# A change to a kernel

A Trainium2 kernel in raw Bass. Each change is traced through the code before it is run; then its result is given, and at the end why.

## The inputs

From the reference program:

~~~python
D_MODEL = 1024
BATCH = 1
SEQ = 512
DEPTH = 2
HEAD_DIM = 64
N_GROUP_HEADS = 4
GROUP_WIDTH = N_GROUP_HEADS * HEAD_DIM
MIX_WIDTH = 4 * GROUP_WIDTH
MLA_Q_RANK = 256
MLA_KV_RANK = 128
MLA_NOPE = 64
MLA_ROPE = 32
MLA_V = 64
SWA_KV_HEADS = 2
SWA_WINDOW = 128
IDX_HEADS = 8
IDX_DIM = 32
DSA_TOPK = 256
FOX_HEADS = 4
D_FF = 4 * D_MODEL
ROPE_THETA = 10000.0
Q_BLOCK = 128
EPS = 1e-6
IN_SPLITS = (
    MLA_Q_RANK, MLA_KV_RANK, MLA_ROPE,
    GROUP_WIDTH, SWA_KV_HEADS * HEAD_DIM, SWA_KV_HEADS * HEAD_DIM,
    GROUP_WIDTH, GROUP_WIDTH, GROUP_WIDTH, IDX_HEADS * IDX_DIM, IDX_DIM, IDX_HEADS,
    GROUP_WIDTH, GROUP_WIDTH, GROUP_WIDTH, FOX_HEADS,
)
IN_WIDTH = sum(IN_SPLITS)
DEPTH_2 = 1
HEADS_PER_GROUP = 8
ATTN_GROUPS = ((128, 1), (512, 4), (2048, 16))
N_GROUPS = len(ATTN_GROUPS)
N_ATTN_HEADS = N_GROUPS * HEADS_PER_GROUP
ATTN_WIDTH = HEADS_PER_GROUP * HEAD_DIM
QKV_WIDTH = N_GROUPS * 3 * ATTN_WIDTH
BLOCK = 128
POOL_WINDOWS = (2, 4, 8, 16)
def setup_inputs(seed=0):
    out = dict(first_inputs(seed))
    for name, value in second_inputs(seed + 1).items():
        if name != "x":
            out[name + "_2"] = value
    return out
def setup_inputs(seed=0):
    import zlib
    import numpy as np
    out = dict(_drawn_inputs(seed))
    spreads = {}
    factors = {'mla_q_norm': 8.0,
     'mla_kv_norm': 6.039,
     'swa_sinks': 8.0,
     'fox_b_f': 2.867,
     'norm_g_2': 3.683,
     'b_ada_2': 8.0,
     'pool_scale_2': 3.308}
    for name, (base, spread) in spreads.items():
        noise = np.random.default_rng([zlib.crc32(name.encode()), seed]).standard_normal(out[name].shape)
        drawn = base * np.exp(spread * noise) if base else spread * noise
        out[name] = __import__('jax').numpy.asarray(drawn.astype(out[name].dtype))
    for name, factor in factors.items():
        out[name] = (out[name] * factor).astype(out[name].dtype)
    return out
~~~

## The kernel

This version passes the check below. Parts that the changes do not touch are left out, as marked.

~~~python
from contextlib import ExitStack
import itertools
import math
import numpy as np
import concourse.bass as bass
from concourse import mybir
F32 = mybir.dt.float32
F32R = mybir.dt.float32r
BF16 = mybir.dt.bfloat16
ALU = mybir.AluOpType
ACT = mybir.ActivationFunctionType
AX = mybir.AxisListType
P = 128
D_MODEL = 1024
SEQ = 512
DEPTH = 2
TT = SEQ // P
KT = D_MODEL // P
D_FF = 4 * D_MODEL
EPS = 1e-6
TOP_K = 128
# ... lines 22 to 25 left out
ROUNDS = TOP_K // 8
# ... lines 27 to 39 left out
HALF_K = KT // 2
# ... lines 41 to 50 left out
LAYER_UNITS = TT * LAYER_JOBS
LAYER_PIECES = 2 * LAYER_JOBS
TR_NORM1 = 0
TR_IDX = TR_NORM1 + KT
TR_NORM2 = TR_IDX + 3
LAYER_TR = TR_NORM2 + KT
PAIRS = [(g, hp) for g in "DAC" for hp in range(2)]
ITEMS = [(p, TT - 1 - n if p == len(PAIRS) - 1 else n) for p in range(len(PAIRS)) for n in range(TT)]
NI = len(ITEMS)
def qk_units(p):
    return 2 if PAIRS[p][0] == "C" else 4
def next_qk(i):
    p = ITEMS[min(i, NI - 1)][0] + 1
    if i % TT not in (1, 2) or p == len(PAIRS):
        return p, ()
    return p, range(2) if i % TT == 1 else range(2, qk_units(p))
def number_turns():
    qk = {(0, n): n for n in range(qk_units(0))}
    at, pt = qk_units(0), {}
    for i in range(NI + 1):
# ... lines 71 to 79 left out
QK_NO, PT_NO, LAYER_TURNS = number_turns()
HALF_TURNS = LAYER_TURNS // 2
MIX_ORDER = (0, 1, 2, 3, 4, 6, 7, 5)
MID_HIGH = {6: slice(0, 2), 8: slice(2, 4)}
# ... lines 84 to 89 left out
SIDE = ([("L",)] + [("U", t) for t in range(TT)] + [("K",)]
        + [("P", hp, qt) for hp in range(2) for qt in range(TT)] + [("F",), ("M",)])
NS = len(SIDE)
AT = {item: n for n, item in enumerate(SIDE)}
NB = 2 * TT
def units(n):
    return {"L": ("st", "s"), "U": ("s", "s"), "K": ("st", "s"), "P": ("to", "t"), "F": ("s", ""), "M": ("s", "s")}[SIDE[n][0]]
def number_units(odd):
    at = {}
    for n in range(NS + 1):
        if n and "t" in units(n - 1)[odd]:
            at[n - 1, "t"] = len(at)
        if n < NS and "s" in units(n)[odd]:
            at[n, "s"] = len(at)
        if n and "o" in units(n - 1)[odd]:
            at[n - 1, "o"] = len(at)
    return at
EVEN, ODD = number_units(0), number_units(1)
EVENS, ODDS = len(EVEN), len(ODD)
SCORE = {n: i for i, n in enumerate(n for n in range(NS) if SIDE[n][0] == "P")}
def last_unit(table, n):
    return max(table.get((n, w), -1) for w in "sto")
def continues(n):
    return n < NS or "t" in units(n - 1)[0]
def side_steps(first, end):
    return sum(continues(n) + (n > 0 and SIDE[n - 1][0] == "P") for n in range(first, end))
def spread(first, end, count):
    return {pos: (pos - first + 1) * count // (end - first) - (pos - first) * count // (end - first)
            for pos in range(first, end)}
HOSTED = {JOB_IDX: {}, JOB_A: {18: 3, 21: 1, 25: 1, 29: 1},
          JOB_B: {1: 1, 6: 1, 11: 1, **spread(12, 32, side_steps(0, AT["K",]))},
          JOB_C: spread(14, 32, side_steps(AT["K",], AT["K",] + 3)),
          JOB_D: spread(0, 32, side_steps(AT["K",] + 3, AT["K",] + 6)),
# ... lines 123 to 130 stand in the diff
    inv = (np.float32(1.0) / np.power(np.float32(10000.0), np.arange(half, dtype=np.float32) * np.float32(2.0)
                                      / np.float32(dim)).astype(np.float32)).astype(np.float32)
    ang = (np.arange(SEQ, dtype=np.float32)[:, None] * inv[None, :]).astype(np.float32).astype(np.float64)
    tab = np.stack([np.cos(ang), np.sin(ang)]).astype(np.float32)
    return np.ascontiguousarray(tab.reshape(2, TT, P, half).transpose(2, 0, 1, 3))
def mask_tables():
    i, j = np.arange(P)[:, None], np.arange(P)[None, :]
    before = np.where(j > i, 0.0, NEG)
    causal = np.where(j <= i, 0.0, NEG)
    upto = np.where(i <= j, 1.0, 0.0)
    return np.concatenate([before, causal, upto, np.ones((P, P)), np.eye(P)], axis=1).astype(np.float32)
B2_GROUPS = (1, 2, 0)
B2_WINDOW = ((128, 1), (512, 4), (2048, 16))
B2_H = 8
B2_HEADS = B2_H * len(B2_WINDOW)
STRIDE = 4
NUM_BUCKETS = 32
SKEW = 3 * P
PACK = B2_H * HD + 2 * B2_H
POOL_WINDOWS = (2, 4, 8, 16)
PAD = 16
D_ATTN = B2_H * HD
COL_QKV = 0
COL_Z = 3 * 3 * D_ATTN
COL_U = COL_Z + D_ATTN
COL_ZP = COL_U + 512
# ... lines 157 to 163 left out
ADA_TILES = KT // FFN_GROUPS
# ... lines 165 to 172 left out
assert TOTAL_PIECES % RAW_SLOTS == 0
# ... lines 174 to 182 left out
def item_base(g):
    return sum(len(ITEMS2[x]) for x in B2_GROUPS[:B2_GROUPS.index(g)])
TR2_NORM = TR0
TR2_Z = TR2_NORM + KT
NI2 = sum(len(x) for x in ITEMS2.values())
# ... lines 188 to 215 left out
def loads_upto(c):
    parts = [len(PROJ_PARTS[x // 2]) if x // 2 < PROJ_JOBS else 1 for x in range(c + 1) if x % RAW_SLOTS == c % RAW_SLOTS]
    return 16 * sum(parts)
# ... lines 219 to 222 left out
assert FIRST_GROUP_PIECE % RAW_SLOTS == 0
HI_PER_LAYER = 3 * KT
# ... lines 225 to 244 left out
def build(nc, A, out):
    ctx = ExitStack()
    with ctx:
        def sem(name):
            return ctx.enter_context(nc.semaphore(name))
# ... lines 250 to 267 left out
        gain1, gain2 = base.place("gain1", [P, KT]), base.place("gain2", [P, KT])
# ... lines 269 to 275 left out
        c_col = base.place("c_col", [P, KT])
# ... lines 277 to 281 left out
        h_hi, h_lo = room.place("h_hi", [P, KT, SEQ], F32R), room.place("h_lo", [P, KT, SEQ], F32R)
# ... lines 283 to 287 left out
        assert room.at <= free_at
# ... lines 289 to 296 left out
        assert early.at <= room.at
# ... lines 298 to 304 left out
        assert early.at <= room.at
# ... lines 306 to 317 left out
        assert late.at <= free_at + 4 * TT * IDX_W
# ... lines 319 to 323 left out
        assert room.at <= nc.sbuf_top
        room = Room(nc, xn_at)
        junk = room.place("junk", [P, TT, D_MODEL])
        u_hi, u_lo = room.place("u_hi", [P, KT, SEQ], F32R), room.place("u_lo", [P, KT, SEQ], F32R)
# ... lines 328 to 358 left out
        assert ada_end <= last_at
        room = Room(nc, last_at)
        gate_row, gain_row = room.place("gate_row", [P, D_MODEL]), room.place("gain_row", [P, D_MODEL])
        mod_b, mod = room.place("mod_b", [P, 2 * KT]), room.place("mod", [P, 2 * KT])
        norm_col, pool_gain = room.place("norm_col", [P, KT]), room.place("pool_gain", [P, 4])
# ... lines 364 to 369 left out
        G = ctx.enter_context(nc.psum_tensor("G", [P, 4, 512], F32))
        S = ctx.enter_context(nc.psum_tensor("S", [P, 4, 512], F32))
# ... lines 372 to 381 left out
        turn_filled, even_drained, odd_drained = (
            sem(n) for n in ("turn_filled", "even_drained", "odd_drained"))
# ... lines 384 to 389 left out
        o_filled, o_drained = sem("o_filled"), sem("o_drained")
# ... lines 391 to 394 left out
        hi_ready = sem("hi_ready")
        mix_split = sem("mix_split")
# ... lines 397 to 473 left out
        def block_of(job):
            return {QKV + 9: 0, QKV + 10: 4}.get(job, job % 5)
# ... lines 476 to 487 left out
        def second_squares(act, half):
            at = slice(512 * half, 512 * half + 512)
# ... lines 490 to 497 left out
        def second_scalar(act, last_piece):
            def ahead(job, half):
# ... lines 500 to 508 left out
                act.activation(w_hi[:, c % SPLIT_SLOTS], raw[:, c % RAW_SLOTS], ACT.Copy).then_inc(high_ready, 1)
# ... lines 510 to 513 left out
            for k in range(KT):
# ... lines 515 to 519 left out
                act.activation(h_full[:, k % 2, :], S[:, k % 4, :], ACT.Identity, scale=mod[:, KT + k:KT + k + 1],
# ... lines 521 to 533 left out
            def take_odd(g, i):
# ... lines 535 to 537 left out
                act.activation(own(g, by_tile(g, prob2[:, it % 2, 1, :]), blocks),
                               own(g, by_tile(g, S[:, 2 * (it % 2) + 1, :]), blocks), ACT.Copy).then_inc(odd2_taken, 1)
# ... lines 540 to 555 left out
            def host2(job):
                dst = far if job == Z_JOB else qkv[:, 4 * block_of(job):4 * block_of(job) + 4]
                for pos in range(32):
                    if pos == 15:
                        ahead(job, 0)
                    if pos >= 16 and pos % 4 == 3:
                        t = pos // 4 - TT
                        if t == 0 and job in put_out:
                            act.wait_ge(o_drained, OV0 + put_out[job] + PAIR_CREDIT)
                        act.wait_ge(bank_filled, unit2(job) + t + 1)
                        to, bank = dst[:, t, :], G[:, t, :]
# ... lines 567 to 569 left out
                        act.activation(to, bank, ACT.Copy).then_inc(bank_drained, 1)
                    for _ in range(HOSTED2[job].get(pos, 0)):
# ... lines 572 to 578 left out
            act.wait_ge(o_drained, OV0 + NI2 + PAIR_CREDIT)
# ... lines 580 to 582 left out
            for n in range(4):
# ... lines 584 to 586 left out
                for t in range(TT):
                    act.wait_ge(bank_filled, unit2(GATE_JOBS + n) + t + 1)
                    act.activation(gates[n][:, t, :], G[:, t, :], ACT.Sigmoid).then_inc(bank_drained, 1)
# ... lines 590 to 593 left out
            for j in range(2):
                at = slice(512 * j, 512 * j + 512)
# ... lines 596 to 602 left out
        def second_vector(dve, step, root, normal_rows):
            def mean_square(t):
                dve.wait_ge(half_squared, 4 * TT + TT + t + 1)
                one = slice(t, t + 1)
                step.done(dve.tensor_tensor(sumsq[:, one], halves[:, 0, 0, one], halves[:, 1, 0, one], ALU.add))
                dve.tensor_scalar(var[:, one], sumsq[:, one], 1.0 / D_MODEL, EPS, ALU.mult, ALU.add).then_inc(var_ready, 1)
            def scaled_row(t):
                dve.wait_ge(std_ready, DEPTH + 1 + t + 1)
                one = slice(t, t + 1)
# ... lines 612 to 623 left out
            for t in range(TT):
                dve.tensor_scalar(xn2[:, t, :], xn2[:, t, :], rstd2[:, 0, t:t + 1], None, ALU.mult).then_inc(xn2_ready, 1)
                if t == 0:
                    dve.wait_ge(mod_filled, 1)
                    step.done(dve.tensor_tensor(mod[:], S[:, 3, 0:2 * KT], mod_b[:], ALU.add))
                    dve.scalar_tensor_tensor(mod[:, KT:2 * KT], mod[:, KT:2 * KT], 1.0, norm_col[:], ALU.add,
                                             ALU.mult).then_inc(mod_ready, 1)
            for k in range(KT):
                if k == HALF_K:
                    dve.wait_ge(mod_filled, 2)
                    for n in range(2):
                        at = slice(512 * n, 512 * n + 512)
                        ins = dve.tensor_tensor(gate_row[:, at], G[:, 2 + n, :], gate_row[:, at], ALU.add)
# ... lines 637 to 641 left out
            def row_maxima(g, i):
# ... lines 643 to 645 left out
                for e in range(2):
                    table = bias_far[:, g - 1] if g else bias_near[:]
                    heads = slice(2 * tile0 + e, 2 * (tile0 + tiles) + e - 1, 2)
# ... lines 649 to 654 left out
                for e in range(2):
                    heads = slice(2 * tile0 + e, 2 * (tile0 + tiles) + e - 1, 2)
# ... lines 657 to 659 left out
                heads = slice(2 * tile0, 2 * (tile0 + tiles))
# ... lines 661 to 668 left out
            def take_output(g, i):
                it = item_base(g) + i
                _, m, tile0, tiles, _ = ITEMS2[g][i]
                dve.wait_ge(o_filled, OV0 + it + 1)
                n = 2 * HD * tiles
                rows = sum_b if g == 2 else sum_a
                dve.tensor_copy(rows[:, m, 2 * HD * tile0:2 * HD * tile0 + n], S[:, 2 * (it % 2), 0:n]).then_inc(o_drained, 1)
            ov, om, od = slice(0, D_ATTN), slice(D_ATTN, D_ATTN + B2_H), slice(D_ATTN + B2_H, PACK)
# ... lines 677 to 705 left out
            for gn, g in enumerate(B2_GROUPS):
                for before, now in host_order(g):
# ... lines 708 to 711 left out
                    if before is not None:
                        if g == 0 and before == 0:
                            dve.wait_ge(pack_saved, 16)
                        take_output(g, before)
                dve.wait_ge(o_drained, OV0 + item_base(g) + len(ITEMS2[g]) + PAIR_CREDIT)
# ... lines 717 to 760 left out
            for e in range(2):
                for t in range(TT):
                    a = gates[e][:, t, :]
                    dve.wait_ge(bank_filled, unit2(BRANCH + e) + t + 1)
                    dve.tensor_tensor(a, a, G[:, t, :], ALU.mult).then_inc(bank_drained, 1)
                for t in range(TT):
                    a, b = gates[e][:, t, :], gates[2 + e][:, t, :]
                    dve.wait_ge(bank_filled, unit2(BRANCH + e) + TT + t + 1)
                    dve.tensor_tensor(b, b, G[:, t, :], ALU.mult).then_inc(bank_drained, 1)
# ... lines 770 to 772 left out
            for j in range(2):
                for t in range(TT):
                    dve.wait_ge(bank_filled, unit2(OUT2 + j) + t + 1)
                    n, at = t % 2, slice(512 * j, 512 * j + 512)
                    tmp = win[:, n, PAD:]
                    dve.tensor_tensor(tmp, G[:, t, :], gate_row[:, at], ALU.mult).then_inc(bank_drained, 1)
# ... lines 779 to 788 left out
        def second_tensor(pe, three, product, in_rows, in_columns, turn):
# ... lines 790 to 794 left out
            for k in range(2 * KT):
# ... lines 796 to 807 left out
            for n in range(2):
                at = slice(2 * D_MODEL + 512 * n, 2 * D_MODEL + 512 * n + 512)
                ins = pe.matmul(G[:, 2 + n, :], ones, ada_sum[:, at], start=True, stop=True)
# ... lines 811 to 818 left out
            def give_scores(g, i):
                it = item_base(g) + i
                _, m, tile0, tiles, blocks = ITEMS2[g][i]
                if it >= 2:
                    pe.wait_ge(o_drained, OV0 + it - 1 + PAIR_CREDIT)
                q = slice(P * m, P * m + P)
                k = q if g else slice(P * (m + 1 - blocks), P * m + P)
                queries, keys, _ = places(g)
                for n in range(tiles):
                    for e in range(2):
                        at = slice(HD * e, HD * e + HD)
# ... lines 830 to 842 left out
            def give_output(g, i):
# ... lines 844 to 857 left out
                ins.then_inc(o_filled, 1)
# ... lines 859 to 871 left out
            def host2(job):
                def step2(pos):
                    for _ in range(HOSTED2[job].get(pos, 0)):
# ... lines 875 to 886 left out
            def mixing(pos):
                if pos % 3 == 1 and pos // 3 < 4:
                    k = pos // 3
                    if k == 0:
                        pe.wait_ge(o_drained, OV0 + NI2 + PAIR_CREDIT)
# ... lines 892 to 906 left out
            for e in range(2):
                for half, (hi, lo) in enumerate(((at_hi, at_lo), (pt_hi, pt_lo))):
                    pe.wait_ge(low_ready, piece2(BRANCH + e) + half + 1 + RAW_SLOTS)
                    for t in range(TT):
                        unit = unit2(BRANCH + e) + TT * half + t
                        pe.wait_ge(bank_drained, unit + 1)
                        for k in range(4):
                            ins = three(G[:, t, :], w_hi[:, half, k, P * t:P * t + P], w_lo[:, half, k, P * t:P * t + P],
# ... lines 915 to 919 left out
        def head_rows(p, what, e, t):
            g, hp = PAIRS[p]
            if g == "D":
                return (fox_q if what == "q" else fox_k)[:, t, 2 * hp + e, :]
            if g == "A":
                return (mla_q if what == "q" else mla_k)[:, t, 2 * hp + e, :]
            at = P * hp + (0 if what == "q" else 2 * P)
            return rows_c[:, t, at:at + P]
        def head_width(p):
            return {"D": FOX_K, "A": MLA_QK, "C": P}[PAIRS[p][0]]
        def qk_places(p):
            if PAIRS[p][0] in "DA":
                return [("q", 0, 0), ("q", 1, 1), ("k", 0, 2), ("k", 1, 3)]
            return [("q", 0, 0), ("k", 0, 2)]
        def score_scale(p):
            return (MLA_QK if PAIRS[p][0] == "A" else HD) ** -0.5
        def key_tiles(i):
            return list(range(ITEMS[i][1] + 1))
        def window_tiles(n):
            qt = SIDE[n][2]
            return list(range(max(qt - 1, 0), qt + 1))
        def bank(n, odd):
            return S[:, 2 * (n % 2) + odd, :]
        def mixed(g, n):
            return {"D": mixT_da, "A": mixT_da, "B": mixT_bc, "C": mixT_bc}[g][:, n + (2 if g in "AC" else 0), :]
        def output_bank(i):
            return [G[HD * e:HD * e + HD, 2 + i % 2, 0:P] for e in range(2)]
        def select_at(qt):
            at = sum(n + 1 for n in range(1, qt)) * P
            return select[:, at:at + (qt + 1) * P]
        def chosen(qt):
            at = 2 * sum(n + 1 for n in range(1, qt)) * P
            return select[:].bitcast(BF16)[:, at:at + (qt + 1) * P]
        @block.sync
        def _(sp):
            def cols(w, l, half, c0, c1, k0=0):
                rows = slice((k0 + half * HALF_K) * P, (k0 + (half + 1) * HALF_K) * P)
# ... lines 957 to 963 left out
            for l in range(DEPTH):
# ... lines 965 to 1012 left out
                def group_loads(g):
                    for c in range(2 * GROUP_JOBS):
                        job, half, slot = c // 2, c % 2, c % RAW_SLOTS
                        slot_free(number + (g * (2 * GROUP_JOBS) + (FIRST_GROUP_PIECE + c + 1)))
                        n0, kh = 512 * (job % 2), slice(half * HALF_K, (half + 1) * HALF_K)
# ... lines 1018 to 1024 left out
                        if c == 4 and l == DEPTH - 1:
                            sp.wait_ge(ada_free, g + 1)
                            rows = slice(ADA_TILES * g * P, ADA_TILES * (g + 1) * P)
# ... lines 1028 to 1039 left out
        def _(pool):
# ... lines 1041 to 1043 left out
            def split_low(number, c):
                pool.wait_ge(high_ready, number + 1)
                for k in range(0, HALF_K, 2):
                    part = slice(k, k + 2)
# ... lines 1048 to 1061 left out
            for l in range(DEPTH):
# ... lines 1063 to 1065 left out
                for i in range(NI):
# ... lines 1067 to 1078 left out
        def _(act):
            def split_high(c, loads, jobs_before):
# ... lines 1081 to 1085 left out
                act.activation(w_hi[:, c % SPLIT_SLOTS], raw[:, c % RAW_SLOTS], ACT.Copy).then_inc(high_ready, 1)
# ... lines 1087 to 1095 left out
            def high_T(gain, tr, first=0, end=KT):
                for k in range(first, end):
                    act.wait_ge(tr_filled, tr + (k + 1))
                    scale = 1.0 if gain is None else gain[:, k:k + 1]
                    act.activation(h_hi[:, k, :], S[:, k % 4, :], ACT.Copy, scale=scale).then_inc(hi_ready, 1)
# ... lines 1101 to 1103 left out
            act.activation(junk[:, 0, 0:KT], gain1[:], ACT.Copy).then_inc(tables_warm, 1)
            act.wait_ge(tables_warm, 1)
            act.wait_ge(slots_cleared, 1)
            def first_high(c):
                act.wait_ge(raw_loaded[c], 16)
                act.activation(w_hi[:, c], raw[:, c], ACT.Copy).then_inc(high_ready, 1)
            for l in range(DEPTH):
                unit, tr, jobs = l * LAYER_UNITS, l * LAYER_TR, l * LAYER_JOBS
                item0, turns, score0 = l * NI, l * LAYER_TURNS, l * LAYER_SC + NB
# ... lines 1113 to 1118 left out
                def rows_out(job, t, parts):
# ... lines 1120 to 1122 left out
                    if job == JOB_A:
                        for n, (at, width) in enumerate(((0, 256), (256, 128))):
                            junk_at = (3 - n) * P * TT * n + width * t
                            act.activation(squares[:].rearrange("p k n -> p (k n)")[:, junk_at:junk_at + width],
                                           G[:, t, at:at + width], ACT.Square, scale=rstd[:, t:t + 1],
                                           accum_out=m_sumsq[:, TT * n + t:TT * n + t + 1]).then_inc(m_sumsq_ready, 1)
                    for dst, src in parts:
                        ins = act.activation(dst, src, ACT.Copy, scale=rstd[:, t:t + 1])
                    ins.then_inc(bank_drained, 1)
                def rows_parts(job, t):
                    if job == JOB_D:
                        return [(dst[:, t, :, 0:HD], G[:, t, at:at + 256].rearrange("p (h d) -> p h d", h=HEADS))
                                for dst, at in ((fox_q, 0), (fox_k, 256))]
                    rows = {JOB_IDX: rows_idx, JOB_B: rows_b, JOB_A: rows_a, JOB_V: rows_v, JOB_C: rows_c}[job]
                    return [(rows[:, t, :], G[:, t, 0:PROJ_N[job]])]
# ... lines 1138 to 1144 left out
                def side():
# ... lines 1146 to 1153 left out
                    for n in range(NS + 1):
                        if n and "t" in units(n - 1)[1]:
                            act.wait_ge(side_odd, odds + (ODD[n - 1, "t"] + 1))
                            width = P * len(window_tiles(n - 1))
                            act.activation(prob_b[(n - 1) % 2][1][:, 0:width], bank(n - 1, 1)[:, 0:width], ACT.Copy
                                           ).then_inc(odd_taken, 1)
                        if n < NS:
                            start(n)
                        if n == AT["L",]:
# ... lines 1163 to 1167 left out
                def start(n):
# ... lines 1169 to 1175 left out
                    if kind == "K":
                        ins = act.activation(qkT_b[:, 1, :], bank(n, 1), ACT.Copy)
                    elif kind == "L":
                        ins = act.activation(cqT[:, 1, :], bank(n, 1), ACT.Copy, scale=q_gain[:, 1:2])
                    elif kind == "U":
# ... lines 1181 to 1186 left out
                        act.activation(mla_k[:, t, :, 0:HD], kv[:, :, 0:HD], ACT.Copy, scale=factor)
                        ins = act.activation(mla_v[:, t, :].rearrange("p (h d) -> p h d", h=HEADS), kv[:, :, HD:2 * HD],
                                             ACT.Copy, scale=factor)
                    else:
                        ins = act.activation(mixT_bc[:, 1, :], bank(n, 1), ACT.Copy)
                    ins.then_inc(odd_taken, 1)
                def window_exponentials(n):
                    hp = SIDE[n][1]
                    width = P * len(window_tiles(n))
                    act.wait_ge(neg_max_ready, l * LAYER_SC + (SCORE[n] + 1))
                    for e in range(2):
                        h = hp + 2 * e
# ... lines 1199 to 1204 left out
                def host(job):
                    for pos in range(32):
# ... lines 1207 to 1210 left out
                        for _ in range(HOSTED[job].get(pos, 0)):
# ... lines 1212 to 1215 left out
                if l == 0:
# ... lines 1217 to 1219 left out
                    high_T(gain1, tr + TR_NORM1, HALF_K, KT)
# ... lines 1221 to 1223 left out
                    high_T(gain1, tr + TR_NORM1)
                act.wait_ge(params_loaded, l * 80 + 80)
                square_sums(junk, lambda t: act.wait_ge(bank_drained, unit + (UNITS_CREDIT + t + 1 - TT)))
                square_roots(l)
                for job in (JOB_IDX, JOB_A, JOB_B, JOB_C, JOB_D, JOB_V):
                    host(job)
                def exponentials(i):
                    p, qt = ITEMS[i]
                    width = P * len(key_tiles(i))
                    act.wait_ge(neg_max_ready, score0 + (i + 1))
                    if i >= 2:
                        act.wait_ge(turn_filled, turns + (PT_NO[i - 2, 1] + 1))
                    for e in range(2):
                        ins = act.activation(prob[:, i % 2, e, 0:width], S[:, 2 * (i % 2) + e, 0:width], ACT.Exp,
                                             bias=neg_max[:, i % 2, e:e + 1], accum_out=row_sum[:, i % 4, e:e + 1])
                    ins.then_inc(score_drained, 1)
                def take_qk(p, units_now):
                    for n in units_now:
                        m, (what, _, at), no = head_width(p), qk_places(p)[n], QK_NO[p, n]
                        if no % 2:
                            act.wait_ge(turn_filled, turns + (no + 1))
                            act.activation(qkT[0:m, p % 2, at, :], G[0:m, no if no < 4 else 1, :], ACT.Copy,
                                           scale=score_scale(p) if what == "q" else 1.0).then_inc(odd_drained, 1)
                def take_probs(i):
                    width = P * len(key_tiles(i))
                    act.wait_ge(turn_filled, turns + (PT_NO[i, 1] + 1))
# ... lines 1250 to 1255 stand in the diff
                    act.wait_ge(bank_filled, (jobs + PROJ_JOBS) * TT)
                    ins = act.activation(w_hi[:, c % SPLIT_SLOTS, part], raw[:, c % RAW_SLOTS, part], ACT.Copy)
                    if part.stop == HALF_K:
                        ins.then_inc(high_ready, 1)
                def high_mix(k):
                    act.activation(h_hi[:, k, :], mixed("ABCD"[k // 2], k % 2), ACT.Copy).then_inc(hi_ready, 1)
                take_qk(0, range(qk_units(0)))
                next(steps)
                exponentials(0)
                for i in range(NI + 1):
                    take_qk(*next_qk(i))
                    if i + 1 < NI:
# ... lines 1268 to 1273 stand in the diff
                        if k == 0:
                            act.wait_ge(o_drained, item0 + (4 * TT + PAIR_CREDIT))
                            act.wait_ge(even_taken, evens + EVENS)
                        high_mix(k)
# ... lines 1278 to 1283 stand in the diff
                ahead(OUT_JOB, 1)
                ahead(OUT_JOB + 1, 0)
                high_T(gain2, tr + TR_NORM2, 0, HALF_K)
                ahead(OUT_JOB + 1, 1)
                high_T(gain2, tr + TR_NORM2, HALF_K, KT)
                square_sums(junk, lambda t: act.wait_ge(
                    bank_drained, unit + (TT * (OUT_JOB + 1) + t + 1 + UNITS_CREDIT)))
                def group(g, last):
                    unit_g = unit + g * (TT * GROUP_JOBS)
                    hidden = l * LAYER_HIDDEN + g * HIDDEN_UNITS
                    jobs_g = jobs + g * GROUP_JOBS
                    def ahead_g(job, half):
                        c = 2 * (job + 1) + half
                        s = c % RAW_SLOTS
                        if job + 1 < GROUP_JOBS:
                            upto = LOADS_TO_GROUPS[s] + 16 * (c // RAW_SLOTS + 1)
                            split_high(c, l * LAYER_LOADS[s] + (g * GROUP_LOADS + upto), jobs_g + (FFN_JOB + job + 1))
                        else:
                            upto = LOADS_TO_GROUPS[s] + GROUP_LOADS + 16
                            split_high(c, l * LAYER_LOADS[s] + (g * GROUP_LOADS + upto), jobs_g + (FFN_JOB + job + 1))
                    for job in range(2):
                        ahead_g(job, 0)
                        for t in range(TT):
                            n = TT * job + t
                            act.wait_ge(bank_filled, unit_g + (TT * (FFN_JOB + job) + t + 1))
                            act.wait_ge(hidden_split, hidden + (n + 1))
                            act.activation(relu[:, n % 2, :], G[:, t, :], ACT.Relu).then_inc(bank_drained, 1)
# ... lines 1311 to 1331 left out
        def _(dve):
# ... lines 1333 to 1335 left out
            for s in (tr_drained, even_drained, odd_drained, small_drained, score_drained, o_drained, hidden_split):
# ... lines 1337 to 1355 left out
            def low_T(gain, hi_no, first=0, end=KT):
# ... lines 1357 to 1370 left out
                step.done(dve.tensor_tensor(x2, x2, cos, ALU.mult))
                dve.tensor_tensor(x1, x1, a, ALU.subtract)
                step.done(dve.tensor_tensor(x2, x2, b, ALU.add))
            dve.wait_ge(ident_loaded, 16)
            dve.tensor_copy(ident_few[:], ident)
            for l in range(DEPTH):
                unit, tr, item0, score0 = l * LAYER_UNITS, l * LAYER_TR, l * NI, l * LAYER_SC + NB
                turns, evens = l * LAYER_TURNS, l * EVENS
                def stored(job):
                    dve.wait_ge(bank_drained, unit + (TT * (job + 1) + UNITS_CREDIT))
                dve.wait_ge(gain1_loaded, l * 16 + 16)
                low_T(gain1, l * HI_PER_LAYER)
                dve.wait_ge(params_loaded, l * 80 + 80)
                if l == 0:
                    dve.wait_ge(const_loaded, 48)
                    dve.tensor_copy(window_few[:], window)
                inverse_norms(l * 2, l)
                dve.engine_nop().then_inc(rstd_ready, 1)
                if l == 0:
                    dve.memset(rel_row[NUM_BUCKETS:NUM_BUCKETS + 1, :], NEG).then_inc(rel_ready, 1)
                    dve.wait_ge(line_filled, 1)
                    dve.tensor_copy(line[0:B2_H], S[0:B2_H, 0:3, 0:SKEW]).then_inc(line_ready, 1)
                def top_round(qt, n):
                    left = work[:, 0:P * (qt + 1)]
                    src = left if n else select_at(qt)
                    step.done(dve.max(top8[:], src))
                    step.done(dve.match_replace(left, top8[:], src, TAKEN))
# ... lines 1398 to 1411 stand in the diff
                            mark(1 + r // ROUNDS)
                            if r // ROUNDS:
                                dve.engine_nop().then_inc(heads_ready, 1)
                def rotate_c(first):
                    rotate(rows_c[:].rearrange("p t (h d) -> p t h d", h=8), rope64, 8, 32, first, first + 1)
                def latent_norms():
                    dve.wait_ge(m_sumsq_ready, (l + 1) * 2 * TT)
                    dve.tensor_scalar(m_var[:, 0:TT], m_sumsq[:, 0:TT], 1.0 / 256, EPS, ALU.mult, ALU.add)
                    dve.tensor_scalar(m_var[:, TT:2 * TT], m_sumsq[:, TT:2 * TT], 1.0 / 128, EPS, ALU.mult,
                                      ALU.add).then_inc(m_var_ready, 1)
                    stored(JOB_A)
                    z = rows_a[:, :, 416:420]
                    step.done(dve.tensor_tensor(gate_z[:], z, gate_bias[:].unsqueeze(1).broadcast_to([P, TT, HEADS]), ALU.add))
                    dve.scalar_tensor_tensor(gate_a[:], gate_z[:], -1.0, gate_z[:], ALU.mult,
                                             ALU.max).then_inc(gate_abs_ready, 1)
                def latent_scales():
                    if l == 0:
                        dve.wait_ge(line_saved, 16)
                    dve.wait_ge(m_std_ready, l + 1)
                    inverse_root(m_var[:], m_std[:], m_rstd[:], m_newton[:])
                    dve.engine_nop().then_inc(m_rstd_ready, 1)
                    x1, x2 = rows_a[:, :, 384:400], rows_a[:, :, 400:416]
                    cos, sin = rope32[:, 0], rope32[:, 1]
                    a, b = (turn[:, n, 0:TT * 16].rearrange("p (t d) -> p t d", t=TT) for n in range(2))
                    dve.tensor_tensor(a, x2, sin, ALU.mult)
                    step.done(dve.tensor_tensor(b, x1, sin, ALU.mult))
# ... lines 1438 to 1446 left out
                def chores(n, output):
                    if n < NS and SIDE[n][0] == "U":
# ... lines 1449 to 1451 left out
                    if n == AT["K",] - 1:
# ... lines 1453 to 1455 left out
                    if n == AT["K",] + 3 and not output:
                        stored(JOB_C)
                    if output and AT["K",] + 3 <= n <= AT["K",] + 2 + TT:
                        rotate_c(n - AT["K",] - 3)
                    if n >= 1:
                        top_rounds()
                def window_maxima(n):
                    _, hp, qt = SIDE[n]
# ... lines 1464 to 1467 left out
                    dve.scalar_tensor_tensor(neg_max[:, half, :], sinks[:, hp:hp + 3:2], -1.0, neg_max[:, half, :], ALU.mult,
# ... lines 1469 to 1509 left out
                def window_output(n):
                    _, hp, qt = SIDE[n]
# ... lines 1512 to 1515 left out
                    dst = rows_b[:, qt, 0:HEADS * HD].rearrange("p (h d) -> p h d", h=HEADS)[:, hp:hp + 3:2, :]
# ... lines 1517 to 1526 left out
                for n in range(IDX_PRODUCTS):
                    qt, h = n // 8 + 1, n % 8
                    acc = select_at(qt)
                    dve.wait_ge(idx_positive, l * IDX_PRODUCTS + (n + 1))
                    w = w_idx[:, qt, h:h + 1]
                    part = S[:, n % 4, 0:P * (qt + 1)]
# ... lines 1533 to 1537 left out
                    if h == 7:
                        dve.wait_ge(idx_drained, l * IDX_PRODUCTS + (8 * qt + IDX_CREDIT))
                        diag = acc[:, P * qt:P * qt + P]
                        step.done(dve.tensor_tensor(diag, diag, causal, ALU.add))
                latent_norms()
                for n in range(AT["M",]):
                    if n and "t" in units(n - 1)[0]:
                        take_more(n - 1)
                    if n == AT["U", 0]:
                        latent_scales()
                        log_forget()
                    if n < NS:
# ... lines 1550 to 1555 left out
                        window_output(n - 1)
                        chores(n, True)
                dve.engine_nop().then_inc(heads_ready, 1)
                def take_qk(p, units_now):
                    for n in units_now:
                        m, (what, _, at), no = head_width(p), qk_places(p)[n], QK_NO[p, n]
                        if no % 2 == 0:
                            dve.wait_ge(turn_filled, turns + (no + 1))
                            dve.tensor_scalar(qkT[0:m, p % 2, at, :], G[0:m, no if no < 4 else 0, :], score_scale(p) if what == "q" else 1.0,
                                              None, ALU.mult).then_inc(even_drained, 1)
                def row_maxima(i):
                    width, half = P * len(key_tiles(i)), i % 2
                    dve.wait_ge(score_filled, score0 + (i + 1))
                    dve.tensor_reduce(neg_max[:, half, :], S[:, 2 * half:2 * half + 2, 0:width], AX.X, ALU.max,
                                      negate=True).then_inc(neg_max_ready, 1)
                def invert_sums(i):
                    dve.wait_ge(score_drained, score0 + (i + 1 + PAIR_CREDIT))
                    dve.reciprocal(inv_sum[:, i % 4, :], row_sum[:, i % 4, :]).then_inc(inv_ready, 1)
                def take_probs(i):
                    width = P * len(key_tiles(i))
                    dve.wait_ge(turn_filled, turns + (PT_NO[i, 0] + 1))
                    if i >= 2:
                        dve.wait_ge(o_filled, item0 + (i - 1))
                    dve.tensor_copy(probT[:, i % 2, 0, 0:width], G[:, 0, 0:width]).then_inc(even_drained, 1)
                def split_mix(first, end):
                    for n in range(first, end):
                        k = MIX_ORDER[n]
# ... lines 1583 to 1594 stand in the diff
                for i in range(NI + 2):
                    take_qk(*next_qk(i))
                    if i + 1 < NI:
                        row_maxima(i + 1)
                    if i == 0:
# ... lines 1600 to 1616 stand in the diff
                        dst = X[:, t, 512 * col:512 * col + 512]
                        factor = 1.0 if scale is None else scale[:, t:t + 1]
                        dve.scalar_tensor_tensor(dst, G[:, t, :], factor, dst, ALU.mult, ALU.add).then_inc(bank_drained, 1)
                add_to_x(unit + TT * OUT_JOB, 0)
                low_T(gain2, l * HI_PER_LAYER + 2 * KT, 0, HALF_K)
                add_to_x(unit + TT * (OUT_JOB + 1), 1)
                low_T(gain2, l * HI_PER_LAYER + 2 * KT, HALF_K, KT)
                step.done(mean_squares(l * 2 + 1))
                step.done(dve.reciprocal(inv_square[:], var[:]))
                step.restart()
                def group(g):
                    unit_g = unit + g * (TT * GROUP_JOBS)
                    hidden = l * LAYER_HIDDEN + g * HIDDEN_UNITS
                    last = l == DEPTH - 1
                    for n in range(HIDDEN_UNITS):
                        dve.wait_ge(bank_drained, unit_g + (TT * FFN_JOB + n + 1 + UNITS_CREDIT))
                        dve.wait_ge(hidden_split, hidden + (n + PAIR_CREDIT))
                        step.done(dve.tensor_tensor(square[:], relu[:, n % 2, :], relu[:, n % 2, :], ALU.mult))
                        step.done(dve.tensor_copy(u_hi[:, n, :], square[:]))
                        dve.tensor_tensor(u_lo[:, n, :], square[:], u_hi[:, n, :].bitcast(F32),
                                          ALU.subtract).then_inc(hidden_split, 1)
                    if last:
                        for n in range(ADA_PARTS):
                            add_modulation(g, n)
                    for j in range(2):
                        first = unit_g + TT * (FFN_JOB + 2 + j)
                        dve.wait_ge(bank_drained, first + UNITS_CREDIT)
                        for t in range(TT):
                            add_to_x(first, j, inv_square, [t])
                            if last and g == FFN_GROUPS - 1:
# ... lines 1647 to 1649 left out
                                at = slice(512 * j, 512 * j + 512)
# ... lines 1651 to 1653 left out
                def add_modulation(g, n):
                    if n == 0:
                        dve.wait_ge(ada_loaded, 16 * (g + 1))
                    tile, at = n // 3, slice(D_MODEL * (n % 3), D_MODEL * (n % 3) + D_MODEL)
# ... lines 1658 to 1673 left out
        def _(pe):
# ... lines 1675 to 1678 left out
            def product(unit, number, operands, n=512, inputs_ready=None, between=None, hosted=None):
                for half in range(2):
# ... lines 1681 to 1683 left out
                    for t in range(TT):
                        if half == 0:
                            pe.wait_ge(bank_drained, unit + (t + 1))
                        for kk in range(HALF_K):
                            ins = three(G[:, t, 0:n], *operands(t, half * HALF_K + kk, half, kk),
# ... lines 1689 to 1714 left out
            def turn_rows(tr, rows_of, first=0, end=KT):
# ... lines 1716 to 1719 left out
            for l in range(DEPTH):
                unit, tr, item0, score0 = l * LAYER_UNITS, l * LAYER_TR, l * NI, l * LAYER_SC + NB
                number, turns, halves = l * LAYER_PIECES, l * LAYER_TURNS, l * HALF_TURNS
                evens, odds = l * EVENS, l * ODDS
                def project(job, inputs_ready=None):
                    n = PROJ_N[job]
                    product(unit + TT * job, number + 2 * job, in_rows(h_hi, h_lo, n), n, inputs_ready,
                            hosted=lambda pos: advance(HOSTED[job].get(pos, 0)))
# ... lines 1728 to 1730 left out
                def side():
# ... lines 1732 to 1737 left out
                    for r in range(IDX_ROUNDS):
                        qt, first = r // 2 + 1, 4 * (r % 2)
                        pe.wait_ge(idx_drained, l * IDX_PRODUCTS + (4 * r + IDX_CREDIT))
                        for h in range(first, first + 4):
                            at = slice(32 * (h % 4), 32 * (h % 4) + 32)
                            pe.matmul(S[:, h % 4, 0:P * (qt + 1)], qiT[at, h // 4, P * qt:P * qt + P],
                                      kiT[at, 0:P * (qt + 1)], start=True, stop=True).then_inc(idx_filled, 1)
                        yield
                    for n in range(NS + 1):
                        if n and "t" in units(n - 1)[0]:
                            give_more(n - 1)
                        if n < NS:
# ... lines 1750 to 1767 left out
                def start(n):
# ... lines 1769 to 1787 left out
                    elif kind == "U":
                        t = SIDE[n][1]
                        if t == 0:
                            pe.wait_ge(even_taken, evens + (EVEN[AT["L",], "t"] + 1))
                            pe.wait_ge(odd_taken, odds + (ODD[AT["L",], "s"] + 1))
# ... lines 1793 to 1798 left out
                    else:
                        assert AT["P", 1, TT - 1] <= n - 2
# ... lines 1801 to 1814 left out
                def window_scores(n):
                    _, hp, qt = SIDE[n]
                    tiles = window_tiles(n)
                    if n == AT["K",] + 1:
                        pe.wait_ge(even_taken, evens + (EVEN[n - 1, "t"] + 1))
                        pe.wait_ge(odd_taken, odds + (ODD[n - 1, "s"] + 1))
                    for e in range(2):
                        at = slice(HD * e, HD * e + HD)
                        pe.matmul(bank(n, e)[:, 0:P * len(tiles)], qkT_b[at, 2 * hp, P * qt:P * qt + P],
                                  qkT_b[at, 1, P * tiles[0]:P * (qt + 1)], start=True, stop=False)
                    mask = window_few[:, 0 if qt else P:2 * P]
# ... lines 1826 to 1851 left out
                turn_rows(tr + TR_NORM1, x_columns, HALF_K, KT)
# ... lines 1853 to 1864 left out
                pe.wait_ge(even_taken, evens + (EVEN[AT["F",], "s"] + 1))
                def turn_free(no):
                    pe.wait_ge(odd_drained if no % 2 else even_drained, halves + (no // 2 + 2))
                def turn_bank(no):
                    return G[:, no if no < 4 else no % 2, :]
# ... lines 1870 to 1872 left out
                def give_qk(p, units_now):
                    for n in units_now:
# ... lines 1875 to 1882 left out
                        ins.then_inc(turn_filled, 1)
                def give_scores(i):
                    p, qt = ITEMS[i]
                    g = PAIRS[p][0]
# ... lines 1887 to 1891 left out
                    for e, bank in enumerate(banks):
                        if g in "DA":
                            at, q, k = slice(0, head_width(p)), e, 2 + e
                        else:
                            at, q, k = slice(HD * e, HD * e + HD), 0, 2
                        pe.matmul(bank, qkT[at, p % 2, q, P * qt:P * qt + P],
                                  qkT[at, p % 2, k, P * tiles[0]:P * (qt + 1)], start=True, stop=False)
                    if g == "C" and qt:
                        pe.wait_ge(heads_ready, l * LAYER_HEADS + qt)
                    mask = chosen(qt) if g == "C" and qt else window_few[:, P:2 * P]
# ... lines 1902 to 1905 left out
                def give_probs(i):
                    pe.wait_ge(prob_scaled, item0 + (i + 1))
                    for e in range(2):
                        no = PT_NO[i, e]
                        turn_free(no)
                        for b in range(len(key_tiles(i))):
                            ins = pe.transpose(G[:, no % 2, P * b:P * b + P], prob[:, i % 2, e, P * b:P * b + P], ident)
                        ins.then_inc(turn_filled, 1)
                def values(p, e, kb):
                    g, hp = PAIRS[p]
                    if g == "A":
                        return mla_v[:, kb, HD * (2 * hp + e):HD * (2 * hp + e) + HD]
                    at = HD * (2 * hp + e) + (256 if g == "D" else 0)
                    return rows_v[:, kb, at:at + HD]
                def give_output(i):
                    p = ITEMS[i][0]
                    tiles = key_tiles(i)
                    turns_taken(PT_NO[i, 1])
                    pe.wait_ge(o_drained, item0 + (i + 1))
# ... lines 1925 to 1928 left out
                    ins.then_inc(o_filled, 1)
                assert AT["M",] % 2 and AT["M",] == NS - 1
                give_qk(0, range(qk_units(0)))
                advance(1)
                pe.wait_ge(odd_taken, odds + (ODD[AT["M",], "s"]))
# ... lines 1934 to 1936 left out
                for i in range(NI + 2):
                    give_qk(*next_qk(i))
                    if i + 1 < NI:
                        give_scores(i + 1)
                    if 0 < i <= NI:
# ... lines 1942 to 1944 left out
                pe.wait_ge(o_drained, item0 + (NI - 1 + PAIR_CREDIT))
                def last_bank_free(pos):
                    if pos == 3 * HALF_K - 1:
                        pe.wait_ge(o_drained, item0 + (NI + PAIR_CREDIT))
                for j in range(2):
                    product(unit + TT * (OUT_JOB + j), number + 2 * (OUT_JOB + j), in_rows(h_hi, h_lo),
                            hosted=None if j else last_bank_free,
                            inputs_ready=lambda half: pe.wait_ge(mix_split, l * KT + HALF_K * (1 + (half or j))),
                            between=(lambda: turn_rows(tr + TR_NORM2, x_columns, 0, HALF_K)) if j else None)
                pe.wait_ge(bank_drained, unit + (TT * FFN_JOB + UNITS_CREDIT))
                turn_rows(tr + TR_NORM2, x_columns, HALF_K, KT)
# ... lines 1956 to 1988 left out
~~~

## The check

Each version is built for the chip and then run in the instruction-level simulator with its race detector on. The run must end, and the outputs must be finite and agree with the reference within bounds. A version can fail by a data race, a semaphore race, a deadlock, NaN or inf, wrong values, a read of memory that it has not written, or a refusal by the build. The simulator fills memory that was never written with NaN and refuses most reads of bytes that still belong to an earlier tile.

## Change 1, to the kernel above

~~~diff
--- before.py
+++ after.py
@@ -123,8 +123,11 @@
           JOB_V: spread(0, 32, side_steps(AT["K",] + 6, AT["M",]))}
 LAYER_SC = NB + NI
 LAYER_OV = NI
-EARLY_ROUNDS = 2 * ROUNDS
-EARLY_STEPS = side_steps(1, NS + 1)
+EARLY_ROUNDS = 9 * ROUNDS // 4
+EARLY_STEPS = side_steps(1, AT["M",]) - 1
+def late_rounds(i):
+    return {3: 2, 0: 1 if i else 0}.get(i % TT, 0)
+assert EARLY_ROUNDS + sum(late_rounds(i) for i in range(4 * TT + 2)) >= 3 * ROUNDS
 assert LAYER_TURNS % 2 == 0
 def rope_tables(dim):
     half = dim // 2
@@ -1250,6 +1253,12 @@
                     if i >= 2:
                         act.wait_ge(o_filled, item0 + (i - 1))
                     act.activation(probT[:, i % 2, 1, 0:width], G[:, 1, 0:width], ACT.Copy).then_inc(odd_drained, 1)
+                def take_output(i):
+                    p, qt = ITEMS[i]
+                    g, hp = PAIRS[p]
+                    q = slice(P * qt, P * qt + P)
+                    act.wait_ge(o_filled, item0 + (i + 1))
+                    act.activation(mixed(g, hp)[:, q], G[:, 2 + i % 2, 0:P], ACT.Copy).then_inc(o_drained, 1)
                 def part_high(part):
                     c = MID_PIECE
                     act.wait_ge(raw_loaded[c % RAW_SLOTS], l * LAYER_LOADS[c % RAW_SLOTS] + loads_upto(c))
@@ -1268,6 +1277,8 @@
                         exponentials(i + 1)
                     if i:
                         take_probs(i - 1)
+                    if i > 1:
+                        take_output(i - 2)
                     if i in MID_HIGH:
                         part_high(MID_HIGH[i])
                     for k in EARLY_SPLITS.get(i, ()):
@@ -1278,6 +1289,7 @@
                 act.wait_ge(o_drained, item0 + (5 * TT + PAIR_CREDIT))
                 for k in MIX_ORDER[HALF_K:KT - 1]:
                     high_mix(k)
+                take_output(NI - 1)
                 act.wait_ge(o_drained, item0 + (NI + PAIR_CREDIT))
                 high_mix(MIX_ORDER[KT - 1])
                 ahead(OUT_JOB, 0)
@@ -1398,14 +1410,14 @@
                 def mark(qt):
                     left = work[:, 0:P * (qt + 1)]
                     step.done(dve.tensor_scalar(chosen(qt), left, TAKEN * 0.9, NEG, ALU.is_gt, ALU.mult))
-                rounds = iter(range(EARLY_ROUNDS + ROUNDS))
+                rounds = iter(range(3 * ROUNDS))
                 round_steps = itertools.count()
                 def top_rounds(count=None):
                     if count is None:
                         k = next(round_steps)
+                        if k >= EARLY_STEPS:
+                            return
                         count = (k + 1) * EARLY_ROUNDS // EARLY_STEPS - k * EARLY_ROUNDS // EARLY_STEPS
-                        if k == EARLY_STEPS - 1:
-                            return
                     for r in itertools.islice(rounds, count):
                         top_round(1 + r // ROUNDS, r % ROUNDS)
                         if r % ROUNDS == ROUNDS - 1:
@@ -1583,12 +1595,6 @@
                         dve.wait_ge(hi_ready, l * HI_PER_LAYER + (KT + n + 1))
                         dve.tensor_tensor(h_lo[:, k, :], mixed("ABCD"[k // 2], k % 2), h_hi[:, k, :].bitcast(F32),
                                           ALU.subtract).then_inc(mix_split, 1)
-                def take_output(i):
-                    p, qt = ITEMS[i]
-                    g, hp = PAIRS[p]
-                    q = slice(P * qt, P * qt + P)
-                    dve.wait_ge(o_filled, item0 + (i + 1))
-                    dve.tensor_copy(mixed(g, hp)[:, q], G[:, 2 + i % 2, 0:P]).then_inc(o_drained, 1)
                 take_qk(0, range(qk_units(0)))
                 start(AT["M",])
                 row_maxima(0)
@@ -1600,17 +1606,19 @@
                         invert_sums(0)
                     if 0 < i <= NI:
                         take_probs(i - 1)
-                    if i > 1:
-                        take_output(i - 2)
-                    top_rounds(2 if i < 4 else 1)
+                    top_rounds(late_rounds(i))
                     if i + 1 < NI:
                         invert_sums(i + 1)
                     if i == NI - 1:
+                        dve.wait_ge(turn_filled, turns + (PT_NO[NI - 2, 1] + 1))
                         split_mix(0, 2)
                     if i == NI:
                         dve.wait_ge(turn_filled, turns + (PT_NO[NI - 1, 1] + 1))
                         split_mix(2, HALF_K)
-                split_mix(HALF_K, KT)
+                dve.wait_ge(o_filled, item0 + NI - 1)
+                split_mix(HALF_K, HALF_K + 1)
+                dve.wait_ge(o_filled, item0 + NI)
+                split_mix(HALF_K + 1, KT)
                 def add_to_x(first_unit, col, scale=None, tiles=range(TT)):
                     for t in tiles:
                         dve.wait_ge(bank_filled, first_unit + (t + 1))
~~~

### Trace

1. The diff, in order:
 - `EARLY_ROUNDS`, `EARLY_STEPS`, `late_rounds` and an assert change the number of early top-k rounds and the timing of the rounds.
 - ACT gains `take_output`, reading `G[:, 2 + i % 2, 0:P]`, writing `mixed(g, hp)`, waiting on `o_filled` and raising `o_drained`.
 - ACT calls it in the loop for `i > 1`, and for NI-1 after the loop.
 - `rounds` becomes `3 * ROUNDS`, and the early return moves ahead of the count.
 - DVE loses `take_output` and its `o_filled` waits.
 - DVE gains a `turn_filled` wait before `split_mix(0, 2)` and two `o_filled` waits around the last splits.

2. Round counts. ROUNDS = 128 // 8 = 16, so `EARLY_ROUNDS` = 36. SIDE places L at 0, U at 1..4, K at 5, P at 6..13, F at 14 and M at 15. `side_steps(1, 15)` is 14 plus 8 (n = 7..14), or 22, so `EARLY_STEPS` = 21. DVE's side loop runs n = 0..14. The printed `chores` calls `top_rounds()` once for each n >= 1 and again after each window output, 22 calls if the omitted call sites match. The first step takes 36//21 = 1 round. Step k = 20 brings the total to 36. Step k = 21 returns.

3. Late rounds. i = 3, 7, 11, 15 give 2 each and i = 4, 8, 12, 16 give 1 each, 12 in all. 36 + 12 = 48 = 3 * 16, so the assert holds. The last mark, for qt = 3, comes at DVE i = 16. The first score needing it is item 19, issued at PE i = 18. No cycle forms.

4. Does an earlier mark upset `heads_ready`? Formerly 22 * 32 // 23 = 30 rounds ran before the side loop's final `engine_nop`, so the nop gave count 1. Now round 31 falls at step k = 18 (19*36//21 = 32), at n = 13. The qt = 2 mark therefore gives count 1 and the nop gives 2. `give_scores` waits for `l * LAYER_HEADS + qt`. Count 1 follows mark(1), count 2 follows mark(2), count 3 is mark(3), so the masks are safe.

5. Could another PE wait use count 1 to mean that all side work is done? The work after step k = 18 includes `window_output(12)`, `window_output(13)` and taking F. F is covered by the printed wait on `EVEN[AT["F",], "s"] + 1`. M's reads of `rows_b` carry `assert AT["P", 1, TT - 1] <= n - 2`, and the EVEN table has an "o" unit for each P. This indicates that a bank-reuse wait covers them, but the exact wait is left out. No printed `heads_ready` wait has the other meaning.

6. Output banks. PE waits for `o_drained >= item0 + i + 1`. With the two-credit scheme, item 0 and item 1 use credit, and item 2 needs item 0 drained from bank 2. ACT drains item 0 at i = 2, item 10 at i = 12, item 22 at i = 24 and item 23 after the loop. After the loop PE waits for NI-1 plus credit, then NI plus credit before bank 3. Both are reached. An fp32 ACT read of PSUM into SBUF is legal.

7. Does ACT's new wait deadlock? At ACT i it needs `give_output(i - 2)`. Beforehand ACT has run `take_qk`, `exponentials(i + 1)` and `take_probs(i - 1)`. PE needs the turns of item i-2, taken at ACT i-1, and freed score banks, given by earlier exponentials. DVE's even turns need no later ACT output. The tail runs for item NI-1 with its turns already taken at i = NI. No cycle appears.

8. Own waits on ACT. `high_mix(0)` waits for 16 outputs, which ACT now produces itself by i = 17. The `EARLY_SPLITS` table is left out, so its first i cannot be read. After the loop the wait for 20 is met because items 0..22 are issued. `take_output(NI - 1)` precedes the wait for 24. These semaphore waits also close ACT's same-engine read after write, which the Trainium skill's VectorE and PSUM notes treat as needing a completion semaphore rather than queue order.

9. Is `o_drained` now raced by two incrementers? DVE gives the initial credit. ACT's first increment follows `o_filled`, which follows PE's wait on that credit. Second-stage DVE increments follow PE outputs gated by the full ACT count. The increments form a chain.

10. DVE reads of `mixed` in `split_mix`. Each waits for `hi_ready`, raised by the ACT `high_mix` that reads the same columns after its `o_drained` wait. That chain carries the take by ACT to DVE for each k that `take_output` writes. The last, k = 5, follows item 23.

11. Do DVE writes to `h_lo` lose protection from the removed waits? Its k slices are 2 KiB each. Four slices are as large as `prob` if fp32, and four as large as `probT`. At NI-1 the new wait covers both transposes of item 22. At NI the existing wait covers item 23. Before k = 4, `o_filled` NI-1 covers parity-0 output reads. Before 6, 7, 5, `o_filled` NI covers the last. The pattern fits a parity-by-parity overlay, though the placements are left out.

12. Other orders DVE got from its own take: `probT` reuse still has `o_filled` inside `take_probs`. `neg_max` reuse is covered by `score_drained`. `inv_sum` slot (i+1)%4 was last used by item i-3, long before the observed turn of i-1. ACT's `mixed` writes follow `neg_max_ready` of item i+1, so they follow DVE's earlier work, including any earlier use of those bytes. This also puts `h_hi` writes from i = 17 after the last round at i = 16.

13. Forecast. The riskiest new access is the DVE `h_lo` write over bytes PE may still read. It is closed by the added `turn_filled` and `o_filled` waits as far as the printed lines show. Residual doubt lies in omitted `heads_ready` waits and in `EARLY_SPLITS`. No failure follows from the visible code, so a pass is expected.

Verdict before the run: it passes the check (chance of passing: 80 in 100).

### Result

The version passed the check. It also gave the right result on a Trainium2 chip.

## Why change 1 passed

A near version failed with a data race:

~~~text
RaceCondition: Single-core race (core 0)
WRITE(h_lo_80) without proper synchronization with prior op READ(prob_82) which is PE instruction #1190, but this WRITE is only synchronized with PE instructions through #1189.
Prior Instruction I-7062 :  PE Matmult wait:S[odd_drained]>=34 out=[dt.float32@G_set+512:[[2048, 128], [1, 128]]] in=[dt.float32@masks_53_set+512:[[640, 128], [1, 128]], dt.float32@prob_82_set+512:[[2048, 128], [1, 128]]] start_tensor_calc=True stop_tensor_calc=True is_transpose=True tile_size=(128, 128) tile_position=(0, 0) 
[cut]
~~~

From that version to this one:

~~~diff
--- before.py
+++ after.py
@@ -1611,9 +1611,13 @@
                         invert_sums(i + 1)
                     if i == NI - 1:
+                        dve.wait_ge(turn_filled, turns + (PT_NO[NI - 2, 1] + 1))
                         split_mix(0, 2)
                     if i == NI:
                         dve.wait_ge(turn_filled, turns + (PT_NO[NI - 1, 1] + 1))
                         split_mix(2, HALF_K)
-                split_mix(HALF_K, KT)
+                dve.wait_ge(o_filled, item0 + NI - 1)
+                split_mix(HALF_K, HALF_K + 1)
+                dve.wait_ge(o_filled, item0 + NI)
+                split_mix(HALF_K + 1, KT)
                 def add_to_x(first_unit, col, scale=None, tiles=range(TT)):
                     for t in tiles:
~~~

The easiest place to break was `split_mix(0, 2)` at `i == NI - 1`, where DVE writes `h_lo` over bytes that PE may still read as `prob`. The deleted DVE `take_output(21)` stood before it. Its `o_filled` wait likely also covered item 22's transposes, since PE apparently issues these before that output, though the PE lines are left out.

Of item 22's two turns, `take_probs(22)` waits only for `PT_NO[22, 0]`; its `o_filled` wait reaches only the output of item 20. The added wait on `PT_NO[NI - 2, 1]` restores the missing order.

The near version's message fits this. There are 20 qk turns and 48 prob turns, 68 in all, so `PT_NO[22, 1]` is 65. `turn_free(65)` in layer 0 waits for `65 // 2 + 2` = 34, the printed `odd_drained>=34`. `prob_82` at +512 is slot 0, e = 1, first block. DVE was ordered through PE #1189, likely the last e = 0 transpose, and the read is #1190. The write is likely one of k = 0 and 1. The message does not print k.

The rule comes from the message: a write over aliased bytes must be ordered after the last PE read, and a wait on an earlier PE instruction is not enough. The two added `o_filled` waits plausibly do the same for `probT` reads by `give_output`. No run shows a fault there, and removing them alone was not run. The change also gave the right result on a chip.

The trace in hindsight. The forecast was right. Step 11 decided it: it named both transposes of item 22 and the added wait. Recounted values hold: 22 calls, `EARLY_STEPS` 21, 36 early plus 12 late rounds giving 48, and round 31 at k = 18, n = 13.

Step 8 is false in one phrase: "the Trainium skill's VectorE and PSUM notes treat" same-engine reads so. Of these two, only the VectorE page says it. The PSUM page concerns increments on a trailing nop between engines.

Steps 2, 4, 5, 8 and 11 rested on left-out lines (call sites, bank-reuse waits, `EARLY_SPLITS`, placements). The near message confirms the `h_lo` over `prob` overlay. The pass settles the doubts about `heads_ready` and `EARLY_SPLITS` for the simulator only. The `probT` overlay stays unseen.

To carry over. When a drain moves to another engine, list what its removed wait also ordered, including aliased buffers written later by the old engine. Check that the remaining waits reach the last reading instruction, here the odd transpose and not only the even one.
